# A change to a kernel

A Trainium2 kernel in raw Bass. Each change is traced through the code before it is run; then its result is given, and at the end why.

## The inputs

From the reference program:

~~~python
D_MODEL = 1024
BATCH = 1
SEQ = 256
DEPTH = 2
GRID_W = 64
CTX_LEN = 256
N_MIXERS = 2
N_HYENA = (DEPTH + N_MIXERS - 1) // N_MIXERS
N_MLSTM = DEPTH // N_MIXERS
N_SUB = 3
N_MOD = 3 * N_SUB
D_FF = 2816
NORM_EPS = 1e-6
POS_BASE = 10000.0
HY_ORDER = 2
HY_SHORT = 3
HY_EMB = 33
HY_BANDS = (HY_EMB - 1) // 2
HY_FILT_HIDDEN = 64
HY_DECAY_SLOW = -math.log(1e-2) / 1.5
HY_DECAY_FAST = -math.log(1e-2) / 0.3
ML_INNER = 2 * D_MODEL
ML_HEADS = 4
ML_HEAD_DIM = ML_INNER // ML_HEADS
ML_QKV_BLOCK = 4
ML_CONV = 3
ML_CHUNK = 64
ML_NORM_EPS = 1e-5
ML_FGATE_BIAS_LO = 3.0
ML_FGATE_BIAS_HI = 6.0
kernel_name = 'hyena_mlstm_macaron_dit'
~~~

The reference program's inputs, by name, type and shape:

~~~text
x: float32 [1, 256, 1024]
c: float32 [1, 1024]
ctx: float32 [1, 256, 1024]
c_ctx: float32 [1024]
ada_w: float32 [2, 1024, 9216]
ada_b: float32 [2, 9216]
norm_g: float32 [2, 3, 1024]
final_g: float32 [1024]
ffn_w_in: float32 [2, 2, 1024, 5632]
ffn_w_out: float32 [2, 2, 2816, 1024]
hy_w_in: float32 [1, 1024, 3072]
hy_b_in: float32 [1, 3072]
hy_conv_w: float32 [1, 3, 3072]
hy_conv_b: float32 [1, 3072]
hy_f_w1: float32 [1, 33, 64]
hy_f_b1: float32 [1, 64]
hy_f_w2: float32 [1, 64, 64]
hy_f_b2: float32 [1, 64]
hy_f_w3: float32 [1, 64, 4096]
hy_f_b3: float32 [1, 4096]
hy_f_freq: float32 [1, 2, 64]
hy_log_decay: float32 [1, 2, 2, 1024]
hy_skip: float32 [1, 2, 1024]
hy_w_out: float32 [1, 1024, 1024]
hy_b_out: float32 [1, 1024]
ml_w_up: float32 [1, 1024, 4096]
ml_conv_w: float32 [1, 3, 2048]
ml_conv_b: float32 [1, 2048]
ml_w_q: float32 [1, 512, 4, 4]
ml_w_k: float32 [1, 512, 4, 4]
ml_w_v: float32 [1, 512, 4, 4]
ml_w_gate: float32 [1, 6144, 16]
ml_b_gate: float32 [1, 16]
ml_norm_g: float32 [1, 2048]
ml_skip: float32 [1, 2048]
ml_w_down: float32 [1, 2048, 1024]
~~~

## The kernel

This version passes the check below. Parts that the changes do not touch are left out, as marked.

~~~python
import math
from contextlib import ExitStack
import numpy as np
import concourse.bass as bass
from concourse import mybir
F32 = mybir.dt.float32
F32R = mybir.dt.float32r
ALU = mybir.AluOpType
ACT = mybir.ActivationFunctionType
P = 128
D = 1024
KT = D // P
CTX = 256
LAT = 256
# ... lines 15 to 20 left out
BLK = 2048
# ... lines 22 to 24 left out
HT = DH // P
IT = INNER // P
FILT = 64
EMB = 33
BANDS = (EMB - 1) // 2
NSUB = 6
# ... lines 31 to 36 stand in the diff
G_HYIN, G_HYOUT, G_MLUP, G_MLDN = 33, 45, 115, 131
N_BLOCKS = 172
def column_places():
    at, n = {}, 0
    for name, k in (("norm_g", 48), ("final_g", 8), ("hy_b_in", 24), ("hy_conv_w", 72), ("hy_conv_b", 24),
                    ("hy_skip", 16), ("hy_b_out", 8), ("ml_conv_w", 48), ("ml_conv_b", 16), ("ml_norm_g", 16),
# ... lines 43 to 48 left out
def build(nc, dram):
    at, n_vec = column_places()
    with ExitStack() as ctx:
# ... lines 52 to 57 left out
        def over(name, shape, offset, dt=F32):
            return nc.alloc_sbuf_tensor_at(name, shape, dt, offset=offset)
        def sem(name):
            return ctx.enter_context(nc.semaphore(name))
        h = fixed("h", [P, KT, TOK])
        act_at = place[0]
# ... lines 64 to 70 left out
        ada_at = place[0]
# ... lines 72 to 83 left out
        ident = fixed("ident", [P, P])
# ... lines 85 to 94 left out
        cond_bc = over("cond_bc", [P, 2, D], ada_at)
        ada_w = over("ada_w", [P, 2, D], ada_at + 8192)
# ... lines 97 to 108 left out
        fmlp = over("fmlp", [P, 4, 256], act_at)
        fk = over("fk", [P, 2, 2, 512], act_at + 4096)
        hsq = over("hsq", [P, 3, 2, TOK], act_at + 12288)
        fsq = over("fsq", [P, 2, 2, 512], act_at + 24576)
        fk3 = over("fk3", [P, 2, 2, 512], scr_at)
        fsq3 = over("fsq3", [P, 2, 2, 512], scr_at + 8192)
        fsmall = over("fsmall", [P, 384], tmp_at)
        ada_in = [ada_raw[:, 0], ada_raw[:, 1], over("ada_in2", [P, 4, 512], w_hi_at + 4 * BLK)[:],
                  over("ada_in3", [P, 4, 512], kst_at + 16384)[:], over("ada_in4", [P, 4, 512], kst_at + 24576)[:]]
# ... lines 118 to 125 stand in the diff
        gb = over("gb", [P, KT, 2], tmp_at + 6144)
        pwb = over("pwb", [P, 2, 512], tmp_at + 4096)
        wg4 = over("wg4", [P, 3, IT, 4, 16], kst_at)
        w4 = over("w4", [P, 3, IT, 4], kst_at + 24576)
        v_tok = over("v_tok", [P, 4, INNER], kst_at)
        score = over("score", [P, HEADS, 2, TOK], scr_at)
# ... lines 132 to 135 left out
        bd = over("bd", [P, 2, HT, 3, P], ada_at)
# ... lines 137 to 139 left out
        row_c = over("row_c", [P, 2, TOK], ada_at)
        row_d = over("row_d", [P, 2, TOK], ada_at + 4096)
        row_e = over("row_e", [P, 2, TOK], ada_at + 8192)
        row_g = over("row_g", [P, 2, TOK], ada_at + 12288)
        gsum = over("gsum", [P, TOK], ada_at + 12288)
        mask = over("mask", [P, 2, P], ada_at + 14336)
        pd = [over("pd0", [P, 2, TOK], tmp_at), over("pd1", [P, 2, TOK], ada_at + 4096)]
        w_comb = over("w_comb", [P, IT, 2, 16], tmp_at + 4160)
        ht = [over(f"ht{j}", [P, KT, TOK], act_at + 16384 * j)[:, :, 0:CTX] for j in range(2)]
# ... lines 149 to 152 left out
        ps = ctx.enter_context(nc.psum_tensor("ps", [P, 8, 512], F32))
        s_const, s_tok, s_pos = sem("const_loaded"), sem("tokens_loaded"), sem("pos_loaded")
        s_mlp, s_fdft = sem("mlp_loaded"), sem("filter_dft_loaded")
        s_w3 = [sem(f"w3_loaded{u}") for u in range(4)]
        s_decay = [sem(f"decay_loaded{u}") for u in range(4)]
        s_dft, s_bdt, s_mask, s_out = sem("dft_loaded"), sem("gate_w_loaded"), sem("mask_loaded"), sem("out_stored")
        w_loaded = [sem("w_loaded0"), sem("w_loaded1")]
        w_hi_done, w_lo_done, w_used = sem("w_hi_done"), sem("w_lo_done"), sem("w_used")
        ada_loaded = [sem(f"ada_loaded{s}") for s in range(5)]
        ada_used, ada_evac, ada_cols, ada_mods = sem("ada_used"), sem("ada_evac"), sem("ada_cols"), sem("ada_mods")
        cond_zero, cond_ready = sem("cond_zero"), sem("cond_ready")
        cond_loaded, cond_rows = sem("cond_rows_loaded"), sem("cond_rows_ready")
        adaw_loaded = [sem("adaw_loaded0"), sem("adaw_loaded1")]
        adaw_used, scales_ready, gates_ready = sem("adaw_used"), sem("scales_ready"), sem("gates_ready")
        h_ready, sq_ready, ss_done, std_ready = sem("h_ready"), sem("sq_ready"), sem("ss_done"), sem("std_ready")
        rstd_ready, diag_ready, rb_ready = sem("rstd_ready"), sem("diag_ready"), sem("rb_ready")
        tn_ready, uhi_ready, u_ready = sem("tn_ready"), sem("uhi_ready"), sem("u_ready")
        sq_added, in_free = sem("sq_added"), sem("in_free")
        h_half, sq_half = sem("h_half"), sem("sq_half")
        coef_a_ready, coef_g_ready = sem("coef_a_ready"), sem("coef_g_ready")
        silu_done, mul_done = sem("silu_done"), sem("mul_done")
        in_hi, in_lo, y_done = sem("in_hi"), sem("in_lo"), sem("y_done")
# ... lines 175 to 180 stand in the diff
        masked = sem("masked")
        bd_loaded = [sem("bd_loaded0"), sem("bd_loaded1")]
        xm_ready, xc_step, xc_ready, xs_done = sem("xm_ready"), sem("xc_step"), sem("xc_ready"), sem("xs_done")
        m_done, m_evac, q_done, q_evac = sem("m_done"), sem("m_evac"), sem("q_done"), sem("q_evac")
        v_done, v_evac, gates_out = sem("v_done"), sem("v_evac"), sem("gates_out")
        sc_done, sc_evac, z_evac = sem("sc_done"), sem("sc_evac"), sem("z_evac")
        sel_done, row_act, row_dve = sem("sel_done"), sem("row_act"), sem("row_dve")
        rcol_done, rcol_ready, bc_done, a_dve, a_exp = (
            sem("rcol_done"), sem("rcol_ready"), sem("bc_done"), sem("a_dve"), sem("a_exp"))
        pt_done, pt_evac, pv_done, pv_evac, stat_done = (
            sem("pt_done"), sem("pt_evac"), sem("pv_done"), sem("pv_evac"), sem("stat_done"))
        hn_norm = sem("hn_norm")
        hn_std, hn_ready, hnt_done, ym_step, ym_ready = (
            sem("hn_std"), sem("hn_ready"), sem("hnt_done"), sem("ym_step"), sem("ym_ready"))
        out_ready = sem("out_ready")
        IN_BEFORE = [0, 11, 15, 26, 37, 45]
        OUT_BLOCKS = [G_FFN[0] + 22, G_HYOUT, G_FFN[1] + 22, G_FFN[2] + 22, G_MLDN, G_FFN[3] + 22]
        OUT_N = [NFO, 4, NFO, NFO, 8, NFO]
        NORM_BLOCKS = [0] + [g + n for g, n in zip(OUT_BLOCKS, OUT_N)]
        def ss_col(n, t, w):
            return ps[:, t:t + w, 0] if n else ps[:, 0, t:t + w]
        def spectrum_banks(u, part):
# ... lines 203 to 208 stand in the diff
        ROW = {s: i + 1 for i, s in enumerate(
            ("zero", "gsum0", "gsum1", "i0", "f0", "i1", "f1", "abs", "lf", "cum0", "cum1", "cum2", "cum3", "g",
             "max0", "max1", "max2", "max3", "m"))}
        PE_F = {s: i + 1 for i, s in enumerate(
            ["mlp0", "mlp1", "taps0_0", "taps0_1",
             "taps1_0", "im0", "re0", "taps1_1", "sums0",
# ... lines 215 to 231 left out
        R = slice(0, HEADS)
        block = ctx.enter_context(nc.Block())
        @block.sync
        def _(sp):
            def load_w(g, i=0):
                if g >= 2:
                    sp.wait_ge(w_lo_done, g - 1 + 2 * i)
                src = dram["w_stream"][g] if isinstance(i, int) else \
                    dram["w_stream"][bass.ds(g + 2 * i, 1)].rearrange("a p n -> (a p) n")
                sp.dma_start(w_raw[:, g % 2, :], src).then_inc(w_loaded[g % 2], 16)
            def load_pairs(g, n):
                with sp.Fori(0, n) as i:
                    load_w(g, i)
                    load_w(g + 1, i)
            sp.dma_start(fsmall[:], dram["fsmall"]).then_inc(s_mlp, 16)
            sp.dma_start(vec[:], dram["vec"]).then_inc(s_mlp, 16)
            def filter_unit(u):
                if u >= 2:
                    sp.wait_ge(f_pe, PE_F[f"taps{u - 2}_1"])
                    sp.wait_ge(f_act, ACT_F[f"window{u - 2}_1"])
                sp.dma_start(w3aug[0:FILT + 1, u % 2], dram["w3aug"][u]).then_inc(s_w3[u], 16)
                sp.dma_start(edecay[:, u % 2].rearrange("p d c -> p (d c)"),
                             dram["log_decay"][u].to_broadcast([P, 1024])).then_inc(s_decay[u], 16)
            filter_unit(0)
            sp.dma_start(dft_f[:], dram["dft_f"]).then_inc(s_fdft, 16)
            filter_unit(1)
            sp.dma_start(ones[:], dram["ones"]).then_inc(s_const, 16)
            sp.dma_start(ident[:], dram["ident"]).then_inc(s_const, 16)
            filter_unit(2)
            sp.dma_start(h[:], dram["tokens"]).then_inc(s_tok, 16)
            sp.dma_start(pos[:], dram["pos"]).then_inc(s_pos, 16)
# ... lines 263 to 274 stand in the diff
                sp.dma_start(wg4[:, kind], dram["wg4"][kind]).then_inc(s_bdt, 16)
            sp.dma_start(w4[:], dram["w4"]).then_inc(s_bdt, 16)
            load_pairs(49, 33)
            sp.wait_ge(adaw_used, 2 * ADA_TILES)
            sp.dma_start(bd[:, 0], dram["bd"][0]).then_inc(bd_loaded[0], 16)
            sp.dma_start(bd[:, 1], dram["bd"][1]).then_inc(bd_loaded[1], 16)
            sp.dma_start(mask[:], dram["mask"]).then_inc(s_mask, 16)
            for g in range(115, 121):
                load_w(g)
            sp.wait_ge(v_done, 4)
            sp.dma_start(bd[:, 0], dram["bd"][2]).then_inc(bd_loaded[0], 16)
            for g in range(121, 124):
                load_w(g)
            sp.wait_ge(v_done, 8)
            sp.dma_start(bd[:, 1], dram["bd"][3]).then_inc(bd_loaded[1], 16)
            load_pairs(124, 4)
            load_w(132)
            load_pairs(133, 19)
            load_w(171)
            for k in (0, KT // 2):
                sp.wait_ge(out_ready, k + KT // 2)
                sp.dma_start(dram["out"][:, k:k + KT // 2], out_sb[:, k:k + KT // 2]).then_inc(s_out, 16)
            sp.wait_ge(s_out, 32)
        @block.gpsimd
        def _(pool):
            pool.wait_ge(s_mlp, 32)
            for j in range(2 * ADA_PAIRS):
                if j >= 5:
                    pool.wait_ge(ada_used, j - 4)
                pool.dma_start(ada_in[j % 5], dram["ada_stream"][j]).then_inc(ada_loaded[j % 5], 16)
            pool.wait_ge(ada_used, 2 * ADA_PAIRS)
            pool.dma_start(cond_bc[:].rearrange("p c k -> p (c k)"),
# ... lines 307 to 318 stand in the diff
                now, rest = slice(CTX + jt * P, CTX + jt * P + P), slice(CTX + P, TOK)
                pool.wait_ge(sc_evac, hd + 1)
                if jt == 0:
                    pool.tensor_copy(h[:, it, P:CTX], score[:, hd, jt, rest])
                else:
                    pool.memset(h[:, it, 0:P], 0.0)
                pool.tensor_tensor(h[:, it, jt * P:jt * P + P], score[:, hd, jt, now], mask[:, 1],
                                   ALU.mult).then_inc(masked, 1)
# ... lines 327 to 329 left out
                pool.tensor_tensor(score[:, hd, jt, now], score[:, hd, jt, now], mask[:, 0], ALU.mult).then_inc(masked, 1)
        @block.scalar
        def _(act):
            def split_w(g, i=0):
                if g >= N_BLOCKS:
                    return
                act.wait_ge(w_loaded[g % 2], 16 * (g // 2 + 1) + 16 * i)
                if g >= 2:
                    act.wait_ge(w_used, g - 1 + 2 * i)
                act.activation(w_hi[:, g % 2, :], w_raw[:, g % 2, :], ACT.Copy).then_inc(w_hi_done, 1)
            def squares(n, cols):
# ... lines 341 to 352 left out
                if n < 6:
                    split_w(NORM_BLOCKS[n] + 1)
# ... lines 355 to 370 left out
            def ffn_in(f, cols, first_out):
                g0 = G_FFN[f]
                def step(p, i=0):
                    if p > 0 or f > 0:
                        act.wait_ge(mul_done, NFI * f + p + i)
                    act.wait_ge(w_used, g0 + 2 * p + 1 + 2 * i)
                    if p == 0:
                        split_w(g0 + 2)
                    act.activation(silu_g[:, :, cols], ps[:, 0:2, cols], ACT.Silu).then_inc(silu_done, 1)
                    if p > 0:
                        split_w(g0 + 2 * p + 2, i)
                    if p == NFI - 1:
                        first_out()
                    split_w(g0 + 2 * p + 3, i)
# ... lines 385 to 395 left out
            def out_proj(o, cols, src, first_ready):
                g0, nb = OUT_BLOCKS[o], OUT_N[o]
                def split_in(b, i=0):
                    if b < 2:
                        first_ready(act, b)
                    else:
                        act.wait_ge(w_used, g0 + b - 1 + 2 * i)
# ... lines 403 to 407 left out
                    act.activation(act_hi[:, s:s + 2, cols], src(b, i), ACT.Copy).then_inc(in_hi, 1)
# ... lines 409 to 412 left out
                def first():
# ... lines 414 to 442 left out
            def ada_copy(q):
# ... lines 444 to 446 left out
                act.activation(ada_part[:], ps[:, 4, :], ACT.Copy).then_inc(ada_evac, 1)
# ... lines 448 to 455 left out
            def spectrum_odd(u, part):
                act.wait_ge(f_pe, PE_F[f"{('re', 'im')[part]}{u}"])
                act.activation(kst[:, u // 2, 2 * part + 1, u % 2 * 512:u % 2 * 512 + 512], ps[:, spectrum_banks(u, part)[1], :],
                               ACT.Copy).then_inc(f_act, 1)
# ... lines 460 to 482 left out
            split_w(0)
            ada_copy(3)
            root(0, ALLC)
            split_w(1)
            def hidden_tiles(cols):
                return lambda b, i: hidden[:, bass.ds(2 * b + 4 * i, 2), cols]
            def ffn(f, n, cols):
                first, rest = out_proj(n, cols, hidden_tiles(cols), lambda e, b: e.wait_ge(in_free, 2 * f + b + 1))
                ffn_in(f, cols, first)
# ... lines 492 to 499 left out
            def hy_in(j, i=0):
                for t in range(2):
                    tile = 2 * j + t
                    if tile == 0:
                        act.wait_ge(pad_zero, 1)
                    if t == 0:
                        act.wait_ge(w_used, G_HYIN + j + 1 + 2 * i)
                    if j > 0:
                        act.wait_ge(conv_step, 3 * (tile - 1) + 12 * i)
# ... lines 509 to 530 stand in the diff
            rest()
            squares(2, ALLC)
            affine(2, ALLC)
            ffn(1, 2, ALLC)
            affine(3, ALLC)
            ffn(2, 3, ALLC)
            affine(4, ALLC)
            for j in range(8):
                for t in range(2):
# ... lines 540 to 542 left out
                    if t == 0:
                        act.wait_ge(w_used, G_MLUP + j + 1)
                    if j > 0:
                        act.wait_ge(v_done, 2 * j)
                    act.activation(pad[:, t, :, 1:257],
                                   ps[:, 2 * (j % 2) + t, :].rearrange("p (s n) -> p s n", s=2),
                                   ACT.Copy).then_inc(xm_ready, 1)
                if j == 0:
                    split_w(G_MLUP + 2)
                if j % 2 == 0:
                    act.wait_ge(m_done, j // 2 + 1)
                    act.activation(bd[:, j // 2 % 2, :, 0, :], ps[:, 6, :].rearrange("p (a c) -> p a c", a=HT),
                                   ACT.Copy).then_inc(m_evac, 1)
                if j > 0:
                    split_w(G_MLUP + j + 2)
# ... lines 558 to 563 left out
                for t in range(2):
                    tile = 2 * j + t
                    act.wait_ge(q_done, tile + 1)
                    act.activation(q_head[:, tile % HT, :], ps[:, 4 + t, 0:LAT], ACT.Copy).then_inc(q_evac, 1)
                for t in range(2):
                    tile = 2 * j + t
                    act.wait_ge(v_done, tile + 1)
                    act.activation(v_tok[:, :, tile * P:tile * P + P],
                                   ps[:, 6, :].rearrange("p (a c) -> p a c", a=4), ACT.Copy).then_inc(v_evac, 1)
                if j == 7:
                    split_w(G_MLUP + 10)
                    act.wait_ge(v_done, IT)
                    act.wait_ge(pad_zero, 3)
                    for g in (2, 3):
                        act.activation(gsum[32 * g:32 * g + 16, :], ps[32 * g:32 * g + 16, 7, :],
                                       ACT.Copy).then_inc(gates_out, 1)
                if j % 2:
                    act.wait_ge(sc_done, j // 2 + 1)
                    act.activation(score[:, j // 2], ps[:, 4:6, :], ACT.Copy, scale=DH ** -0.5).then_inc(sc_evac, 1)
            act.wait_ge(xs_done, IT)
            def z_step(z, split=True):
                act.wait_ge(w_used, G_MLUP + 9 + z)
                src = ps[:, 0:2, LATC] if z == 0 else ps[:, 2 + z % 2, :].rearrange("p (t n) -> p t n", t=2)
                act.activation(zs[:, 2 * z:2 * z + 2, :], src, ACT.Silu).then_inc(z_evac, 1)
                if split:
                    split_w(G_MLUP + 10 + z)
# ... lines 590 to 592 left out
            split_w(G_MLUP + 11)
# ... lines 594 to 602 left out
            act.activation(acols[:, 16:32], ps[:, 6, 16:32], ACT.Copy).then_inc(rcol_ready, 1)
# ... lines 604 to 613 left out
            def values(it):
                act.wait_ge(pv_done, it + 1)
                hd = it // 2
                act.activation(ht[it % 2][:, 2 * hd:2 * hd + 2], ps[:, 7 - 7 * (it % 2), :].rearrange("p (a n) -> p a n", a=2),
                               ACT.Copy).then_inc(pv_evac, 1)
# ... lines 619 to 630 left out
            def turned(it):
# ... lines 632 to 634 left out
                act.activation(pt[:, it % 2], ps[:, 6 - 5 * (it % 2), :].rearrange("p (a c) -> p a c", a=4),
                               ACT.Copy).then_inc(pt_evac, 1)
# ... lines 637 to 657 left out
            first, rest = out_proj(4, LATC, lambda b, i: ym[:, bass.ds(2 * b + 4 * i, 2), :],
# ... lines 659 to 668 left out
        def _(dve):
            def split_w(g, i=0):
                if g >= N_BLOCKS:
                    return
                dve.wait_ge(w_hi_done, g + 1 + 2 * i)
                dve.tensor_tensor(w_lo[:, g % 2, :], w_raw[:, g % 2, :], w_hi[:, g % 2, :].bitcast(F32),
                                  ALU.subtract).then_inc(w_lo_done, 1)
# ... lines 676 to 684 left out
            def ada_bias(q):
                dve.wait_ge(ada_cols, q + 1)
                b = vec[:, bass.ds(at["ada_b"] + 4 * q, 4)].rearrange("p (a b) -> p a b", b=1)
                dve.tensor_tensor(mods[:, bass.ds(4 * q, 4), :], ps[:, 5, 0:8].rearrange("p (a b) -> p a b", b=2),
                                  b.to_broadcast([P, 4, 2]), ALU.add).then_inc(ada_mods, 1)
            def ada_tile(c, i=0, per=4):
                s = c % 2
                dve.wait_ge(adaw_loaded[s], 16 * (c // 2 + 1) + 8 * per * i)
                if c > 0:
                    dve.wait_ge(adaw_used, 2 * c - 1 + 2 * per * i)
                for cd in range(2):
                    dve.scalar_tensor_tensor(ada_w[:, s] if cd else ada_prod[:], ada_w[:, s], 1.0, cond_bc[:, cd],
                                             ALU.mult, ALU.mult,
                                             accum_out=mod_cols[:, bass.ds(2 * (ADA_FIRST + c) + cd + 2 * per * i, 1)]
                                             ).then_inc(adaw_used, 1)
# ... lines 700 to 703 left out
            def scales(n):
                if n == 0:
                    dve.wait_ge(ada_mods, ADA_PAIRS)
                else:
                    dve.wait_ge(adaw_used, 2 * (24 * n + 16 - ADA_FIRST))
# ... lines 709 to 711 left out
                dve.scalar_tensor_tensor(coef_a[:, n], mods[:, 24 * n + 8:24 * n + 16, :], 1.0, g,
                                         ALU.add, ALU.mult).then_inc(coef_a_ready, 1)
            def gates(n):
                dve.wait_ge(adaw_used, 2 * (24 * n + 24 - ADA_FIRST))
                biased(24 * n + 16, 8).then_inc(gates_ready, 1)
                dve.wait_ge(gates_ready, n + 1)
                dve.tensor_scalar(coef_g[:, n], mods[:, 24 * n + 16:24 * n + 24, :], 1.0 if n % 3 == 1 else 0.5,
                                  None, ALU.mult).then_inc(coef_g_ready, 1)
# ... lines 720 to 724 left out
            def rms_diag(n, cols):
# ... lines 726 to 729 left out
                dve.tensor_tensor(diag[:, 0:w, :], ident[:].rearrange("p (a c) -> p a c", a=1).to_broadcast([P, w, P]),
                                  cols4[:, 1, 0:w].rearrange("p (t a) -> p t a", a=1).to_broadcast([P, w, P]),
                                  ALU.mult).then_inc(diag_ready, 1)
# ... lines 733 to 763 left out
            def add_squares(n, m, cols):
# ... lines 765 to 767 left out
                dve.tensor_tensor(sq_sum[:, cols], sq[:, 0, cols] if m == 1 else sq_sum[:, cols],
                                  sq[:, m % 2, cols], ALU.add).then_inc(sq_added, 1)
            def ffn_in(f, cols, first_out, c0=0, n_ada=0, between=None):
                g0 = G_FFN[f]
                def step(p, i=0, ada=False):
# ... lines 773 to 779 left out
                    dve.wait_ge(w_used, g0 + 2 * p + 2 + 2 * i)
                    dve.tensor_tensor(hidden[:, bass.ds(2 * p + 2 * i, 2), cols], silu_g[:, :, cols],
                                      ps[:, 2:4, cols], ALU.mult).then_inc(mul_done, 1)
# ... lines 783 to 793 left out
                first = max(inner, 1)
# ... lines 795 to 798 left out
            def out_proj(o, cols):
                g0, nb = OUT_BLOCKS[o], OUT_N[o]
                def split_in(b, src, i=0):
                    dve.wait_ge(in_hi, IN_BEFORE[o] + b + 1 + 2 * i)
                    s = 2 * (b % 2)
                    dve.tensor_tensor(act_lo[:, s:s + 2, cols], src(b, i), act_hi[:, s:s + 2, cols].bitcast(F32),
                                      ALU.subtract).then_inc(in_lo, 1)
# ... lines 806 to 815 left out
                def first():
# ... lines 817 to 847 left out
            def ffn(f, n, cols, c0=0, n_ada=0, between=None):
                first, rest = out_proj(n, cols)
# ... lines 850 to 863 left out
            for stage in range(2):
# ... lines 865 to 867 left out
                dve.tensor_scalar(X, ps[0:FILT, 2, 0:256], bias, col("f_freq", stage)[0:FILT],
                                  ALU.add, ALU.mult).then_inc(f_dve, 1)
                dve.wait_ge(f_dve, n + 1)
                dve.tensor_scalar(N, X, 1.0 / two_pi, magic, ALU.mult, ALU.add).then_inc(f_dve, 1)
                dve.wait_ge(f_dve, n + 2)
                dve.tensor_scalar(N, N, magic, None, ALU.subtract).then_inc(f_dve, 1)
                dve.wait_ge(f_dve, n + 3)
                dve.scalar_tensor_tensor(X, N, -c1, X, ALU.mult, ALU.add).then_inc(f_dve, 1)
                dve.wait_ge(f_dve, n + 4)
                dve.scalar_tensor_tensor(X, N, -c2, X, ALU.mult, ALU.add).then_inc(f_dve, 1)
                dve.wait_ge(f_dve, n + 5)
                dve.scalar_tensor_tensor(X, N, -c3, X, ALU.mult, ALU.add).then_inc(f_dve, 1)
                dve.wait_ge(f_dve, n + 6)
                dve.tensor_scalar(X, X, pi32, -pi32, ALU.min, ALU.max).then_inc(f_dve, 1)
            def taps(u, t):
# ... lines 883 to 886 left out
                dve.scalar_tensor_tensor(k[:, 1, t], ps[:, 2 * t + 1, :], col("tap_mask", t), window[:, 1, t],
                                         ALU.mult, ALU.mult).then_inc(f_dve, 1)
            def sum_diff(u):
# ... lines 890 to 893 left out
                dve.tensor_tensor(fsd[:, 1], k[:, 0], k[:, 1], ALU.subtract).then_inc(f_dve, 1)
                dve.tensor_tensor(fsd[:, 0], k[:, 0], k[:, 1], ALU.add).then_inc(f_dve, 1)
            def spectrum_out(u, part):
                dve.wait_ge(f_act, ACT_F[f"{('re', 'im')[part]}{u}"])
# ... lines 898 to 900 left out
                dve.tensor_tensor(k[:, 1], even, k[:, 1], ALU.subtract).then_inc(f_dve, 1)
            def add_taps(u):
                dve.wait_ge(f_act, ACT_F[f"squares{u}"])
                q = fsq3 if u == 3 else fsq
                dve.tensor_tensor(q[:, 0], q[:, 0], q[:, 1], ALU.add).then_inc(f_dve, 1)
                dve.wait_ge(f_dve, DVE_F[f"half{u}"])
                dve.tensor_tensor(q[:, 0, 0], q[:, 0, 0], q[:, 0, 1], ALU.add).then_inc(f_dve, 1)
            def add_token_squares(b):
                dve.wait_ge(f_act, ACT_F[f"hsq{b}"])
                dve.tensor_tensor(hsq[:, b - 1], hsq[:, b - 1], sq[:] if b == 3 else hsq[:, b], ALU.add).then_inc(f_dve, 1)
            taps(0, 0)
            taps(0, 1)
            for u in range(3):
# ... lines 914 to 918 left out
                if u == 2:
                    dve.wait_ge(s_tok, 16)
                    dve.wait_ge(s_pos, 16)
                    for m in range(KT):
                        dve.tensor_tensor(h[:, m, LATC], h[:, m, LATC], pos[:, m, :], ALU.add).then_inc(h_ready, 1)
# ... lines 924 to 931 left out
            split_w(0)
# ... lines 933 to 937 left out
            split_w(1)
            sum_diff(3)
            add_taps(3)
            def fold_filter_norm():
# ... lines 942 to 945 left out
                dve.tensor_tensor(col("hy_skip", 0, 16), col("hy_skip", 0, 16), rn, ALU.mult).then_inc(f_dve, 1)
                dve.reciprocal(rn, rn).then_inc(f_dve, 1)
                dve.wait_ge(f_dve, DVE_F["rstd"])
                for first in (at["hy_conv_w"], at["hy_conv_w"] + 24, at["hy_conv_w"] + 48, at["hy_conv_b"]):
                    w = vec[:, first + 8:first + 24]
                    last = dve.tensor_tensor(w, w, rn, ALU.mult)
# ... lines 952 to 954 left out
            split_w(G_HYIN + 1)
            dve.memset(pad[:], 0.0).then_inc(pad_zero, 1)
            def conv(dst, t, w0, wn, b0, tile, i, per, step_sem):
                def c(first):
                    return vec[:, bass.ds(first + tile + per * i, 1)]
                n = 3 * tile + 3 * per * i
                dve.tensor_scalar(dst, pad[:, t, :, 1:257], c(w0 + wn), c(b0), ALU.mult, ALU.add).then_inc(step_sem, 1)
                dve.wait_ge(step_sem, n + 1)
                dve.scalar_tensor_tensor(dst, pad[:, t, :, 0:256], c(w0), dst, ALU.mult, ALU.add).then_inc(step_sem, 1)
                dve.wait_ge(step_sem, n + 2)
                dve.scalar_tensor_tensor(dst, pad[:, t, :, 2:258], c(w0 + 2 * wn), dst,
                                         ALU.mult, ALU.add).then_inc(step_sem, 1)
            def hy_in(j, i=0):
                for t in range(2):
                    tile = 2 * j + t
                    dve.wait_ge(pad_ready, tile + 1 + 4 * i)
                    dst = hyp[:, bass.ds(tile + 4 * i, 1), :].rearrange("p a (s n) -> p (a s) n", s=2)
# ... lines 972 to 978 stand in the diff
                steps[0] += 1
                ins.then_inc(hy_step, 1)
            dve.wait_ge(f_dve, DVE_F["folded"])
            hy_in(0)
            for u in range(4):
                dve.wait_ge(k_skip, u + 1)
                k = kst[:, u // 2, 0:2, u % 2 * 512:u % 2 * 512 + 512]
                dve.tensor_tensor(k, k, ps[:, SKIP_BANKS[u], :].rearrange("p (a n) -> p a n", a=1).to_broadcast([P, 2, 512]),
                                  ALU.add).then_inc(k_folded, 1)
            gates(1)
            dve.wait_ge(coef_g_ready, 2)
            b_out = col("hy_b_out", 0, 8).rearrange("p (a b) -> p a b", b=1).to_broadcast([P, KT, 2])
            own(dve.tensor_tensor(gb[:], coef_g[:, 1], b_out, ALU.mult))
            dve.wait_ge(hy_step, steps[0])
            for m in range(KT):
                for c, cd in SEQS:
# ... lines 995 to 1003 stand in the diff
                dve.wait_ge(odd_ready, st + 1)
                dve.wait_ge(fwd_done, 2 * st + 2)
                z = zf[:, (st + 1) % 2].rearrange("p (a t) n -> p a t n", t=2)
                dve.tensor_tensor(z[:, :, 0], ps[:, 0:2, :], z[:, :, 1], ALU.add)
                dve.tensor_tensor(z[:, :, 1], ps[:, 0:2, :], z[:, :, 1], ALU.subtract).then_inc(fwd_evac, 1)
# ... lines 1009 to 1029 stand in the diff
                x = hyp[:, 8 + 8 * o + 4 * c:12 + 8 * o + 4 * c, s * 256:s * 256 + 256]
                dve.wait_ge(inv_done, st + 1)
                if st > 0:
                    dve.wait_ge(z_done, st)
                y = ps[:, inv_bank(st):inv_bank(st) + 2, :].rearrange("p b (t n) -> p (b t) n", t=2)
                dve.tensor_tensor(v, y, x, ALU.mult).then_inc(z_done, 1)
            for st in range(9):
                if st < 8:
                    butterfly(st)
                    pointwise(st)
                if 0 < st < 8:
# ... lines 1041 to 1046 stand in the diff
            split_w(G_FFN[1] + 1)
            ffn(1, 2, ALLC, c0=52, n_ada=NFI)
            norm(3, ALLC)
            split_w(G_FFN[2] + 1)
            def gate_weights():
                dve.wait_ge(s_bdt, 64)
                for kind in range(3):
                    w = w4[:, kind].rearrange("p t (j a) -> p t j a", a=1).to_broadcast([P, IT, 4, 16])
                    ins = dve.tensor_tensor(wg4[:, kind], wg4[:, kind], w, ALU.mult)
                ins.then_inc(comb_step, 1)
                dve.wait_ge(comb_step, 1)
                for kind in range(3):
                    ins = dve.tensor_tensor(wg4[:, kind, :, 0:2], wg4[:, kind, :, 0:2], wg4[:, kind, :, 2:4], ALU.add)
                ins.then_inc(comb_step, 1)
                dve.wait_ge(comb_step, 2)
                for kind in range(3):
                    ins = dve.tensor_tensor(wg4[:, kind, :, 0], wg4[:, kind, :, 0], wg4[:, kind, :, 1], ALU.add)
                ins.then_inc(comb_step, 1)
                dve.wait_ge(comb_step, 3)
                dve.tensor_tensor(w_comb[:, :, 0], wg4[:, 0, :, 0], wg4[:, 1, :, 0], ALU.add)
# ... lines 1067 to 1069 left out
            split_w(G_MLUP + 1)
            dve.memset(pad[:], 0.0).then_inc(pad_zero, 1)
            dve.memset(gsum[:], 0.0).then_inc(pad_zero, 1)
            for j in range(8):
                for t in range(2):
# ... lines 1075 to 1080 left out
                    if tile == 0:
                        split_w(G_MLUP + 2)
                if j > 0:
                    split_w(G_MLUP + j + 2)
                for t in range(2):
                    tile = 2 * j + t
                    dve.wait_ge(xc_ready, tile + 1)
                    dve.tensor_scalar(xs[:, tile, :], xc_head[:, tile % HT, LATC], col("ml_skip", tile), None,
                                      ALU.mult).then_inc(xs_done, 1)
            split_w(G_MLUP + 10)
# ... lines 1091 to 1097 left out
            for dr in range(2):
                dve.tensor_scalar(row_i[R, dr], ps[R, 4 + 2 * dr, :], col("b_gate", 2 * dr)[R], None,
                                  ALU.add).then_inc(row_dve, 1)
                dve.tensor_scalar(row_f[R, dr], ps[R, 5 + 2 * dr, :], col("b_gate", 2 * dr + 1)[R], None,
                                  ALU.add).then_inc(row_dve, 1)
            dve.wait_ge(row_dve, ROW["f1"])
            dve.scalar_tensor_tensor(row_c[R], row_f[R], -1.0, row_f[R], ALU.mult, ALU.max).then_inc(row_dve, 1)
            split_w(G_MLUP + 11)
            dve.wait_ge(row_act, 2)
            dve.scalar_tensor_tensor(row_f[R], row_f[R], 0.0, row_c[R], ALU.min, ALU.subtract).then_inc(row_dve, 1)
            def scans(out, src, second, op, steps_of):
                dve.wait_ge(row_dve, ROW[steps_of[0]] - 1)
                for dr in range(2):
                    for part, c in enumerate((slice(0, CTX), slice(CTX, TOK))):
                        def view(x):
                            return x[:, ::-1] if dr else x
                        if part == 0:
# ... lines 1115 to 1124 left out
            dve.tensor_tensor(row_g[R], row_i[R], row_d[R], ALU.subtract).then_inc(row_dve, 1)
# ... lines 1126 to 1128 left out
            dve.tensor_tensor(row_d[R], row_d[R], row_e[R], ALU.add).then_inc(row_dve, 1)
# ... lines 1130 to 1139 left out
            def inverse_std(g):
# ... lines 1141 to 1144 left out
                dve.scalar_tensor_tensor(acols[:, 176 + a:176 + b],
                                         acols[:, 64 + 2 * a:64 + 2 * b].rearrange("p (a b) -> p a b", b=2)[:, :, 0],
                                         -1.0, acols[:, 160 + a:160 + b], ALU.mult, ALU.mult).then_inc(hn_ready, 1)
            def gate_heads(g, halves):
                dve.wait_ge(z_evac, 8)
                for half in halves:
                    c0 = 8 * g + 4 * half
                    for ct in range(c0, c0 + 4):
                        dve.wait_ge(hnt_done, (ct | 1) + 1)
                        dve.scalar_tensor_tensor(ym[:, ct, :], ps[:, 2 + ct // 2 % 4, ct % 2 * 256:ct % 2 * 256 + 256],
                                                 col("ml_norm_g", ct), xs[:, ct, :], ALU.mult, ALU.add).then_inc(ym_step, 1)
                    dve.wait_ge(ym_step, c0 + 4)
                    dve.tensor_tensor(ym[:, c0:c0 + 4], ym[:, c0:c0 + 4], zs[:, c0:c0 + 4], ALU.mult).then_inc(ym_ready, 1)
            for it in range(8):
# ... lines 1159 to 1174 left out
                dve.tensor_tensor(qn[:, 1:2], qn[:, 1:2], qn_b, ALU.add).then_inc(a_dve, 1)
                dve.wait_ge(a_dve, n + 4)
                dve.scalar_tensor_tensor(rd, qn, -1.0, qn, ALU.mult, ALU.max).then_inc(a_dve, 1)
# ... lines 1178 to 1182 left out
                dve.tensor_scalar(p[:, 0, :], p[:, 0, :], rd[:, 0:1], None, ALU.mult).then_inc(a_dve, 1)
                dve.wait_ge(a_dve, n + 8)
                dve.scalar_tensor_tensor(p[:, 0, :], p[:, 1, :], rd[:, 1:2], p[:, 0, :], ALU.mult, ALU.add).then_inc(a_dve, 1)
# ... lines 1186 to 1193 left out
            first, rest = out_proj(4, LATC)
# ... lines 1195 to 1205 left out
        def _(pe):
            def keep_warm(bank, n):
                for _ in range(n):
                    mm = pe.matmul(ps[0:32, bank, 0:256], cond_pad[:, 0, :],
                                   cond_pad[:].rearrange("p k c -> p (k c)"), start=True, stop=True)
                return mm
# ... lines 1212 to 1216 left out
            def in_block(g, i, bank, cols, frees=False):
# ... lines 1218 to 1228 left out
                mm.then_inc(w_used, 1)
            def in_pair(g, cols, norm_n):
# ... lines 1231 to 1245 left out
                mm.then_inc(w_used, 1)
# ... lines 1247 to 1308 left out
            def chain(n, cols):
                pe.wait_ge(h_ready, 8 * n + 6)
                if n == 1:
                    keep_warm(5, 1).then_inc(w_used, 1)
                    skip_rows(0)
                else:
                    keep_warm(5, 3).then_inc(w_used, 1)
# ... lines 1316 to 1344 left out
            def out_proj(o, cols, between=None):
# ... lines 1346 to 1355 left out
                def step(b, i=0):
# ... lines 1357 to 1379 left out
                    mm.then_inc(w_used, 1)
# ... lines 1381 to 1399 left out
            keep_warm(7, 1)
# ... lines 1401 to 1403 left out
            keep_warm(7, 8)
# ... lines 1405 to 1407 left out
            def taps(u, t):
                if u == 0:
                    pe.wait_ge(f_act, ACT_F["sin1"])
                elif t == 0:
# ... lines 1412 to 1419 left out
            def spectrum(u, part):
                pe.wait_ge(f_dve, DVE_F[("sum", "diff")[part] + str(u)])
                if u == 0:
                    pe.wait_ge(s_fdft, 16)
                for t in range(2):
                    mm = pe.matmul(ps[:, spectrum_banks(u, part)[t], :], dft_f[:, part, t, :], fsd[:, part, t], start=True, stop=True)
                mm.then_inc(f_pe, 1)
            def sums(u):
                pe.wait_ge(f_dve, DVE_F[f"all{u}"])
                for ct in range(4):
                    c = 16 + 4 * u + ct
                    mm = pe.matmul(ps[:, 5, c:c + 1], (fsq3 if u == 3 else fsq)[:, 0, 0, ct * P:ct * P + P], col("one"),
                                   start=True, stop=True)
                mm.then_inc(f_pe, 1)
            keep_warm(7, 8)
# ... lines 1435 to 1451 left out
            keep_warm(7, 3)
            ffn_in(0, 0, ALLC)
            out_proj(0, ALLC)
            def hy_in(j, i=0):
                if j >= 2:
                    pe.wait_ge(pad_ready, 2 * j - 2 + 4 * i)
# ... lines 1458 to 1464 stand in the diff
                o, s, c = st // 4, st // 2 % 2, st % 2
                if o == 0:
# ... lines 1467 to 1508 stand in the diff
            ffn_in(1, 2, ALLC)
            out_proj(2, ALLC)
            ffn_in(2, 3, ALLC)
            out_proj(3, ALLC)
            def up(j):
# ... lines 1514 to 1577 left out
            def z_block(z, middle=None):
# ... lines 1579 to 1593 left out
                mm.then_inc(w_used, 1)
# ... lines 1595 to 1626 left out
            def turn_h(g):
                pe.wait_ge(a_exp, 16)
                pe.wait_ge(z_evac, 8)
                for ct in range(8 * g, 8 * g + 8):
                    pe.wait_ge(hn_norm, 2 * (ct // HT + 1))
                    if g == 1:
                        pe.wait_ge(ym_step, 2 * (ct // 2) - 6)
# ... lines 1634 to 1689 left out
def lay_out(x, c, ctx, c_ctx, ada_w, ada_b, norm_g, final_g, ffn_w_in, ffn_w_out, hy_w_in, hy_b_in, hy_conv_w,
# ... lines 1691 to 1705 left out
    hy_in = in_blocks(hy_w_in[0]).reshape(3, 4, P, BLK)[hy_order].reshape(12, P, BLK)
# ... lines 1707 to 1713 left out
    ada_rows = np.asarray(ada_w).transpose(0, 2, 1).reshape(-1, P, D)[ADA_FIRST:]
# ... lines 1715 to 1777 left out
def kernel(**inputs):
# ... lines 1779 to 1782 left out
    dram = {k: nc.dram_tensor(k + "_dram", a.shape, mybir.dt.from_np(a.dtype), kind="ExternalInput").ap()
            for k, a in arrays.items()}
    dram["out"] = nc.dram_tensor("out_dram", (P, KT, LAT), F32, kind="ExternalOutput").ap()
# ... lines 1786 to 1789 left out
~~~

## The check

Each version is built for the chip and then run in the instruction-level simulator with its race detector on. The run must end, and the outputs must be finite and agree with the reference within bounds. A version can fail by a data race, a semaphore race, a deadlock, NaN or inf, wrong values, a read of memory that it has not written, or a refusal by the build. The simulator fills memory that was never written with NaN and refuses most reads of bytes that still belong to an earlier tile.

## Change 1, to the kernel above

~~~diff
--- before.py
+++ after.py
@@ -31,6 +31,7 @@
 ADA_PAIRS = 4
 ADA_FIRST = 16
 ADA_TILES = 144 - ADA_FIRST
+ADA_FFN = 52
 ALLC, CTXC, LATC = slice(0, TOK), slice(0, CTX), slice(CTX, TOK)
 SEQS = ((slice(0, CTX), 0), (slice(CTX, TOK), 1))
 G_FFN = [0, 49, 82, 139]
@@ -118,8 +119,8 @@
         kst = over("kst", [P, 2, 4, D], kst_at)
         hyp = scratch
         pad = over("pad", [P, 2, 2, 258], tmp_at)
-        dft_h = over("dft_h", [P, 2, 2, P], act_at + 24576)
-        dft_i = over("dft_i", [P, 2, 2, 256], act_at + 28672)
+        dft_h = over("dft_h", [P, 2, 2, P], ada_at + 8192)
+        dft_i = over("dft_i", [P, 2, 2, 256], ada_at + 10240)
         zt = over("zt", [P, 2, 2, 512], act_at)
         zf = over("zf", [P, 2, 4, 512], act_at + 8192)
         pwa = over("pwa", [P, 2, 512], tmp_at)
@@ -175,6 +176,7 @@
         f_pe, f_act, f_dve = sem("filter_pe"), sem("filter_act"), sem("filter_dve")
         pad_zero, pad_ready, conv_step = sem("pad_zero"), sem("pad_ready"), sem("conv_step")
         t_done, t_evac, fwd_done, fwd_evac = sem("t_done"), sem("t_evac"), sem("fwd_done"), sem("fwd_evac")
+        pw_half = sem("pw_half")
         pw_done, inv_done, z_done, hy_step = sem("pw_done"), sem("inv_done"), sem("z_done"), sem("hy_step")
         comb_step = sem("comb_step")
         k_skip, k_folded, odd_ready = sem("k_skip"), sem("k_folded"), sem("odd_ready")
@@ -203,6 +205,8 @@
             return ((6, 7), (4, 0) if u == 3 else (2, 3))[part]
         def rb_bank(n):
             return 6 if n else 4
+        def turn_bank(st):
+            return 4 if st == 1 else 6
         def inv_bank(st):
             return 0 if st == 7 else 4
         SKIP_BANKS = (5, 7, 4, 6)
@@ -263,12 +267,11 @@
             filter_unit(3)
             load_w(0)
             load_w(1)
-            load_pairs(2, 22)
-            load_w(46)
-            sp.wait_ge(w_used, G_HYOUT)
+            load_pairs(2, 18)
+            sp.wait_ge(adaw_used, 2 * ADA_FFN)
             sp.dma_start(dft_h[:], dram["dft_f"]).then_inc(s_dft, 16)
             sp.dma_start(dft_i[:], dram["dft_i"]).then_inc(s_dft, 16)
-            load_w(47)
+            load_pairs(38, 5)
             load_w(48)
             sp.wait_ge(pw_done, 8)
             for kind in range(3):
@@ -307,12 +310,16 @@
                            dram["cond_rows"].to_broadcast([P, 2 * D])).then_inc(cond_loaded, 16)
             for s in range(2):
                 pool.dma_start(ada_w[:, s], dram["ada_rows"][s]).then_inc(adaw_loaded[s], 16)
-            with pool.Fori(1, ADA_TILES // 2) as q:
-                for s in range(2):
-                    pool.wait_ge(adaw_used, 4 * q - 2 + 2 * s)
-                    pool.dma_start(ada_w[:, s],
-                                   dram["ada_rows"][bass.ds(2 * q + s, 1)].rearrange("a p k -> (a p) k")
-                                   ).then_inc(adaw_loaded[s], 16)
+            def ada_rows(first, end):
+                with pool.Fori(first, end) as q:
+                    for s in range(2):
+                        pool.wait_ge(adaw_used, 4 * q - 2 + 2 * s)
+                        pool.dma_start(ada_w[:, s],
+                                       dram["ada_rows"][bass.ds(2 * q + s, 1)].rearrange("a p k -> (a p) k")
+                                       ).then_inc(adaw_loaded[s], 16)
+            ada_rows(1, ADA_FFN // 2)
+            pool.wait_ge(inv_done, 8)
+            ada_rows(ADA_FFN // 2, ADA_TILES // 2)
             pool.wait_ge(s_mask, 16)
             for it in range(8):
                 hd, jt = it // 2, it % 2
@@ -509,22 +516,33 @@
                     act.activation(pad[:, t, :, 1:257],
                                    ps[:, 2 * (j % 2) + t, :].rearrange("p (s n) -> p s n", s=2), ACT.Identity,
                                    bias=vec[:, bass.ds(at["hy_b_in"] + tile + 4 * i, 1)]).then_inc(pad_ready, 1)
-                split_w(G_HYIN + j + 2, i)
-            hy_in(0)
-            hy_in(1)
-            with act.Fori(0, 5) as i:
-                hy_in(2, i)
-                hy_in(3, i)
-            for st in range(8):
+                if j < 11:
+                    split_w(G_HYIN + j + 2, i)
+            def turned_in(st):
                 act.wait_ge(t_done, st + 1)
                 if st >= 2:
                     act.wait_ge(fwd_done, 2 * st - 2)
-                act.activation(zt[:, st % 2], ps[:, 6:8, :], ACT.Copy).then_inc(t_evac, 1)
-                act.wait_ge(fwd_done, 2 * st + 1)
+                act.activation(zt[:, st % 2], ps[:, turn_bank(st):turn_bank(st) + 2, :], ACT.Copy).then_inc(t_evac, 1)
+            hy_in(0)
+            hy_in(1)
+            with act.Fori(0, 4) as i:
+                hy_in(2, i)
+                hy_in(3, i)
+            hy_in(10)
+            act.wait_ge(w_used, G_HYIN + 12)
+            turned_in(0)
+            hy_in(11)
+            turned_in(1)
+            for st in range(8):
+                if st >= 2:
+                    turned_in(st)
+                act.wait_ge(fwd_done, 2 * st + (1 if st else 2))
                 if st >= 2:
                     act.wait_ge(inv_done, st - 1)
                 act.activation(zf[:, (st + 1) % 2].rearrange("p (a t) n -> p a t n", t=2)[:, :, 1], ps[:, 2:4, :],
                                ACT.Copy).then_inc(odd_ready, 1)
+                if st == 2:
+                    split_w(G_HYOUT + 1)
             first, rest = out_proj(1, ALLC, lambda b, i: hyp[:, 2 * b:2 * b + 2, :],
                                    lambda e, b: e.wait_ge(z_done, 7))
             first()
@@ -972,7 +990,7 @@
                     conv(dst, t, at["hy_conv_w"], 24, at["hy_conv_b"], tile, i, 4, conv_step)
                     if tile == 0:
                         split_w(G_HYIN + 2)
-                if j > 0:
+                if 0 < j < 11:
                     split_w(G_HYIN + j + 2, i)
             steps = [0]
             def own(ins):
@@ -995,9 +1013,11 @@
                     ins = dve.tensor_scalar(h[:, m, c], h[:, m, c], gb[:, m, cd:cd + 1], None, ALU.add)
             own(ins)
             hy_in(1)
-            with dve.Fori(0, 5) as i:
+            with dve.Fori(0, 4) as i:
                 hy_in(2, i)
                 hy_in(3, i)
+            hy_in(10)
+            hy_in(11)
             dve.wait_ge(conv_step, 72)
             dve.wait_ge(k_folded, 4)
             def butterfly(st):
@@ -1009,21 +1029,24 @@
             def pointwise(st):
                 o, c = st // 4, st % 2
                 z, k = zf[:, (st + 1) % 2], kst[:, o, :, c * 512:c * 512 + 512]
-                zr, zi, kr, ki = z[:, 0:2], z[:, 2:4], k[:, 0:2], k[:, 2:4]
                 if st > 0:
                     dve.wait_ge(pw_done, st)
                 if st > 1:
                     dve.wait_ge(z_done, st - 1)
                 dve.wait_ge(fwd_evac, st + 1)
-                dve.tensor_tensor(pwa[:], zi, ki, ALU.mult)
-                own(dve.tensor_tensor(pwb[:], zr, ki, ALU.mult))
-                dve.wait_ge(hy_step, steps[0])
-                own(dve.tensor_tensor(zr, zr, kr, ALU.mult))
-                own(dve.tensor_tensor(zi, zi, kr, ALU.mult))
-                dve.wait_ge(hy_step, steps[0] - 1)
-                dve.tensor_tensor(zr, zr, pwa[:], ALU.subtract)
-                dve.wait_ge(hy_step, steps[0])
-                dve.tensor_tensor(zi, zi, pwb[:], ALU.add).then_inc(pw_done, 1)
+                parts = (slice(0, 256), slice(256, 512)) if st in (0, 7) else (slice(0, 512),)
+                for part in parts:
+                    zr, zi, kr, ki = z[:, 0:2, part], z[:, 2:4, part], k[:, 0:2, part], k[:, 2:4, part]
+                    a, b = pwa[:, :, part], pwb[:, :, part]
+                    dve.tensor_tensor(a, zi, ki, ALU.mult)
+                    own(dve.tensor_tensor(b, zr, ki, ALU.mult))
+                    dve.wait_ge(hy_step, steps[0])
+                    own(dve.tensor_tensor(zr, zr, kr, ALU.mult))
+                    own(dve.tensor_tensor(zi, zi, kr, ALU.mult))
+                    dve.wait_ge(hy_step, steps[0] - 1)
+                    dve.tensor_tensor(zr, zr, a, ALU.subtract)
+                    dve.wait_ge(hy_step, steps[0])
+                    dve.tensor_tensor(zi, zi, b, ALU.add).then_inc(pw_done if part.stop == 512 else pw_half, 1)
             def gate(st):
                 o, s, c = st // 4, st // 2 % 2, st % 2
                 v = hyp[:, 4 * c:4 * c + 4, s * 256:s * 256 + 256]
@@ -1041,6 +1064,7 @@
                     gate(st - 1)
             first, rest = out_proj(1, ALLC)
             first()
+            split_w(G_HYOUT + 1)
             gate(7)
             rest()
             norm(2, ALLC)
@@ -1458,7 +1482,7 @@
                 in_block(G_HYIN + j, i, 2 * (j % 2), ALLC)
             in_pair(G_HYIN, ALLC, 1)
             skip_rows(3)
-            with pe.Fori(0, 5) as i:
+            with pe.Fori(0, 4) as i:
                 hy_in(2, i)
                 hy_in(3, i)
             def turn(st):
@@ -1467,42 +1491,61 @@
                     pe.wait_ge(conv_step, 24)
                 else:
                     pe.wait_ge(z_done, st - 3)
-                if st > 0:
+                if st > 1:
                     pe.wait_ge(t_evac, st)
-                else:
+                elif st == 0:
                     pe.wait_ge(k_folded, 4)
                 for t in range(2):
                     for ct in range(4):
                         n = slice(s * 256 + t, s * 256 + 256, 2)
-                        mm = pe.transpose(ps[:, 6 + t, ct * P:ct * P + P], hyp[:, 4 * c + ct, n], ident[:])
+                        mm = pe.transpose(ps[:, turn_bank(st) + t, ct * P:ct * P + P], hyp[:, 4 * c + ct, n], ident[:])
                 mm.then_inc(t_done, 1)
             def forward(st):
                 pe.wait_ge(t_evac, st + 1)
                 if st == 0:
                     pe.wait_ge(s_dft, 32)
-                for t in (1, 0):
-                    if st > 0 and t == 0:
+                for t in (1, 0) if st else (0, 1):
+                    if st == 0:
+                        if t == 1:
+                            pe.wait_ge(pad_ready, 24)
+                    elif t == 1:
+                        pe.wait_ge(odd_ready, st)
+                    else:
+                        if st == 1:
+                            keep_warm(5, 2)
                         pe.wait_ge(fwd_evac, st)
                     for part in range(2):
                         mm = pe.matmul(ps[:, 2 * t + part, :], dft_h[:, part, t, :], zt[:, st % 2, t, :],
                                        start=True, stop=True)
                     mm.then_inc(fwd_done, 1)
             def inverse(st):
-                pe.wait_ge(pw_done, st + 1)
+                if st in (0, 7):
+                    pe.wait_ge(pw_half, 1 if st == 0 else 2)
+                else:
+                    pe.wait_ge(pw_done, st + 1)
                 if 0 < st < 7:
                     pe.wait_ge(z_done, st)
                 for ct in range(4):
+                    if ct == 2 and st in (0, 7):
+                        pe.wait_ge(pw_done, st + 1)
                     for q in range(4):
                         mm = pe.matmul(ps[:, inv_bank(st) + ct // 2, ct % 2 * 256:ct % 2 * 256 + 256],
                                        zf[:, (st + 1) % 2, q, ct * P:ct * P + P], dft_i[:, q // 2, q % 2, :],
                                        start=q == 0, stop=q == 3)
                 mm.then_inc(inv_done, 1)
+            hy_in(10)
             turn(0)
+            turn(1)
+            hy_in(11)
+            pe.wait_ge(pad_ready, 22)
+            keep_warm(1, 2)
             for st in range(9):
-                if st < 7:
+                if 0 < st < 7:
                     turn(st + 1)
                 if st < 8:
                     forward(st)
+                if st == 1:
+                    keep_warm(5, 3)
                 if st > 0:
                     inverse(st - 1)
             out_proj(1, ALLC)
~~~

### Trace

1. The hunks in order.
 - Constant `ADA_FFN = 52`.
 - `dft_h` and `dft_i` move from `act_at + 24576/28672` to `ada_at + 8192/10240`. By the printed shapes `dft_h` is 2·2·128·4 = 2048 bytes and `dft_i` 2·2·256·4 = 4096.
 - New semaphore `pw_half`; new `turn_bank(st)`, 4 for st 1 and 6 otherwise.
 - sync: `load_pairs(2, 18)`, wait `adaw_used >= 104`, two DFT loads, `load_pairs(38, 5)`, `load_w(48)`.
 - gpsimd: the row loop is split at q = 26 with `inv_done >= 8` between.
 - scalar: `hy_in` split guarded by j < 11, loop of 4, `hy_in(10)`, `turned_in(0)`, `hy_in(11)`, `turned_in(1)`, a changed `fwd_done` wait, and `split_w(G_HYOUT + 1)` at st 2.
 - vector: the same guard and loop; `pointwise` in halves at st 0 and 7; `split_w(G_HYOUT + 1)` after `first()`.
 - tensor: loop of 4, `turn`, `forward`, `inverse`, `keep_warm` on banks 5 and 1, and a new order.

2. Weight block indices. `load_pairs(2, 18)` covers 2..37; `load_pairs(38, 5)` covers 38..47; then 48, then `load_pairs(49, 33)`. None is skipped. The slot is g % 2 and each load waits `w_lo_done >= g - 1`, so parity is kept.

3. Split indices. `hy_in(j)` splits G_HYIN + j + 2 = 35 + j. For j = 10 that is block 45 = G_HYOUT; for j = 11 it was 46, now deferred to `split_w(G_HYOUT + 1)`, once on scalar and once on vector. Scalar's `split_w(46)` waits `w_used >= 45`. Block 44 is used by `hy_in(11)`, which gives the 45th increment, issued before the stages on tensor. It follows `turned_in(2)` there, so it is met.

4. Does the deferred split starve a reader of block 46? Vector's `split_w(46)` waits `w_hi_done >= 47`, which scalar gives at st 2, before vector needs it after `first()`. Does vector `first()` need block 46? It handles `split_in` for b 0 and 1 in `act_lo`, and most of it is left out. In scalar, `split_in(b)` for b < 2 calls `first_ready`, which waits `z_done >= 7`. Vector raises z_done to 7 at `gate(6)`, in iteration st 7, ahead of `first()`. On tensor, `out_proj(1)` reads block 46 after `inverse(7)`, so no cycle shows in the printed lines.

5. Does the DFT load's wait close a cycle? `adaw_used >= 104` needs tiles 0..51 on vector, two increments each. Pool's first loop runs q = 1..25, tiles 2..51, plus the two initial loads: 52 tiles exactly. Which vector call consumes them stands in left-out lines: `ffn(1, ..., c0=52, n_ada=NFI)` starts at tile 52, so 0..51 are consumed before it. The old code loaded blocks 2..45 before the DFT loads; the new sync waits before block 38. If tiles up to 51 are consumed in `ffn(0)` (blocks up to 32), or before `hy_in`, the wait is met with block 37 already loaded.
 `gates(1)` gives a check: it waits `adaw_used >= 2·(48 − 16) = 64`, and stands before `hy_in(1)`, so at least 32 tiles come by then. `scales(2)` needs 2·(64 − 16) = 96 and belongs to `norm(2)`, after the stages. No printed `ada_tile` call stands between, and the next range starts at c0 = 52, so 52 tiles fall inside `ffn(0)`: at 4 per step, 13 steps, or 11 steps plus a rest. Nothing printed puts ada tiles within the stages.

6. Memory under the new DFT address. `ada_w` is at `ada_at + 8192`, [P, 2, 1024] fp32, two slots of 4096: slot 0 covers 8192..12287 and slot 1 12288..16383. `dft_h` occupies 8192..10239, `dft_i` 10240..14335. Writers of `ada_w` are pool's DMAs and vector's in-place product for cd = 1. After 104 increments the last in-place write is complete, and both slots' last DMAs (tiles 50, 51) were waited on by vector through `adaw_loaded`.
 Can pool refill early? The second loop at q = 26 would wait `4·26 − 2 = 102` for slot 0, but `pool.wait_ge(inv_done, 8)` stands ahead. inv_done 8 means `inverse(7)`'s last matmul is done; `dft_h`'s last read, `forward(7)`, is earlier on the same tensor queue, where matmuls complete in program order. Readers close.
 `row_e`, `row_g`, `bd`, `gsum` and `mask` overlap too, but are used in the mLSTM part, after adaw_used 256.

7. Does anybody need tiles 52 and up before inv_done 8? `gates(1)` needs 64 and `norm(2)` sits after `rest()`. `scales(2)` needs 96 ≤ 104. `gates(2)` needs 2·(72 − 16) = 112, which is above 104. If called before inv_done 8 it would hang; in vector's printed order nothing calls it before the stages, and `norm(2)` follows `gate(7)`, which waits inv_done 8. `ffn(1, c0=52)` is after that too. Pool is free to go on. No cycle.

8. Pool's later loop values: q = 26 slot 0 waits 102, slot 1 waits 104; tiles 52 and 53. The formula is unchanged. `adaw_loaded` for c = 52 needs 16·27; initial 1 + 25 loads + this one = 27. Agrees.

9. Old space `act_at + 24576..`: only `dft_h/dft_i` left it. `zf` is at `act_at + 8192`, 2·4·512·4 = 16384 bytes, ending at 24576. `zt` is 8192 at `act_at`. But `zt` is now written during `hy_in`: `turned_in(0)` comes before `hy_in(11)`. Which other data lives in `act_at + 0..8191` then? Lines 64 to 70 are left out; the name suggests the split inputs (u hi/lo) that `in_block` may read. Does `hy_in(11)`'s matmul on tensor still read them when scalar writes `zt[:, 0]`? Scalar first does `act.wait_ge(w_used, G_HYIN + 12)` = 45, which is the increment of block 44, `hy_in(11)` on tensor. `w_used` carries one increment per block: block 33 gives the 34th by `hy_in` waiting `G_HYIN + j + 1`, so j = 11 gives 45. That added wait is exactly the guard: zt's write follows the last use of the input. `zf` is first written later still: scalar's `odd_ready` copy after `fwd_done >= 2`.

10. Deadlock test for that order. Tensor: `hy_in(10)`, `turn(0)`, `turn(1)`, `hy_in(11)`. Scalar: `hy_in(10)`, wait w_used 45, `turned_in(0)`, `hy_in(11)`. `turn(0)` waits `conv_step`, 24 by the printed arm, and `k_folded >= 4`. k_folded comes from vector before `hy_in(1)`; conv_step 24 means tiles 0..7, vector j 0..3. `hy_in(11)` on tensor waits `pad_ready >= 20`, from scalar `hy_in(9)`. Block 44 needs splits: scalar's in `hy_in(9)`, vector's in its own `hy_in(9)`. Neither depends on `turned_in`.
 Scalar `hy_in(10)` waits `conv_step >= 3·19` and the next tile's `60`, from vector tiles 18 and 19, met. `split_w(45)` in `hy_in(10)` waits `w_used >= 44`: block 43, `hy_in(10)` on tensor. Met.

11. `conv_step` for `turn(1)`. st 1 is o = 0, s = 0, c = 1, so `hyp[:, 4..7]`, tiles 4..7: 24 covers it. The else arm, `z_done >= st - 3`, applies to o = 1.
 With the condition `if o == 0`, all of st 0..3 read tiles 0..7, complete at 24. For st 0 and 1 the `t_evac` wait is dropped because banks differ: 6,7 against 4,5. `turn(2)` in bank 6 waits `t_evac >= 2`, covering both.

12. Banks in the interleave. `hy_in(10)` uses banks 0,1 and `hy_in(11)` banks 2,3, from `2 * (j % 2)`. `turn(0)` writes 6,7, `turn(1)` 4,5. Earlier users of 4..7: `SKIP_BANKS` (5,7,4,6), read by vector until `k_folded` 4, which `turn(0)` waits for; `turn(1)` follows in the queue. The rb banks for norm 1 (6) precede.
 `keep_warm(1, 2)` writes bank 1 after `pad_ready >= 22`, so scalar's reads of tiles 20, 21 (banks 0,1) are complete.

13. `forward(0)`, order t = 0 then 1: t = 0 writes banks 0,1, free by `pad_ready >= 22`. t = 1 writes 2,3 after `pad_ready >= 24`. Scalar reaches pad_ready 24 in `hy_in(11)`, which needs conv_step of tiles 20, 21 only. Forward(0) needs `t_evac >= 1`, before it. fwd_done: 1 for t = 0, 2 for t = 1; scalar's `fwd_done >= 2` at st 0 reads banks 2,3. Right. Vector's butterfly waits `odd_ready >= 1`, `fwd_done >= 2`.
 fwd order for st ≥ 1: t = 1 first, waiting `odd_ready >= st`, so the copy of the prior odd half is finished; then t = 0 waits `fwd_evac >= st`. Scalar waits `2·st + 1`. Consistent.

14. `keep_warm(5, 2)` in `forward(1)`, bank 5. `turn(1)` filled 4,5; `forward(1)` first waits `t_evac >= 2`, so scalar's read is complete. `inverse(0)` then writes banks 4,5 afterwards. `keep_warm(5, 3)` at st = 1 stands between `forward(1)` and `inverse(0)`: same queue. inverse(0) writes with `start=q == 0`, so stale bits and values are overwritten. The `keep_warm` operand `cond_pad` must be live; its address is left out, though keep_warm is already used with it in `chain`, and the result is discarded.

15. `inverse` halves. st 0 waits `pw_half >= 1` and reads ct 0, 1, columns 0..255 of each q; at ct 2 waits `pw_done >= 1`. Vector's first part covers columns 0..255 of all four q rows. st 7: `pw_half` 2, then pw_done 8. The second part writes columns 256..511, disjoint. A pw_half increment is on the last `zi` add; is the `zr` subtract, with no increment, ordered ahead of the reader? Vector is a strict FIFO, and the old code likewise signalled on the last add. The Trainium skill's vector page says the next op does not start until the pipe empties, unless not held, so this rests on in-order completion: both go through one write path to different q rows.

16. Vector within `pointwise`: the second part writes `pwa`/`pwb` at columns 256..511, disjoint from the first. `hy_step` waits: a's write carries no increment, but b's does, and `hy_step >= steps[0]` follows. `zi·kr` overwrites zi after a was computed: b's wait covers. `zr − a` waits steps − 1, then `zi + b` steps. Each part counts on from the last. `pwb`/`pwa` shares `tmp_at` with `pad`: pwa [0..4096) and pwb 4096..8191; pad is 4128 bytes. Is pad still read at st 0? Vector waits `conv_step >= 72`, so the last convolution read is complete, and scalar's pad writes precede it. `gb` at 6144 is consumed before `hy_in(1)`.

17. Scalar `zf` write for st: slot (st + 1) % 2, with `inv_done >= st - 1` at st ≥ 2. That slot is last read by `inverse(st - 2)`, the (st − 1)th increment. Vector's work in that slot precedes it. Closes. `zf` slot 1 at st 0 lies at `act_at + 16384`: free after w_used 45, as in step 9, if the split inputs span up to there. Scalar's `fwd_done` at st 0 is itself later than block 44.

18. `zt[:, 1]` in `turned_in(1)`: no wait beyond t_done 2; w_used 45 was waited already. `turned_in(2)` waits `fwd_done >= 2`, covering both t of stage 0. `turn(2)` is issued at st = 1 before `forward(1)`, waits `t_evac >= 2`, which scalar gives after `hy_in(11)`. Scalar's st 0 waits fwd_done 2, no dependence on `turn(2)`.
 `turn` at 4: `z_done >= 1`, from `gate(0)`, in vector's st 1, needing `inv_done 1` by `inverse(0)` at tensor st 1. `turn(4)` is at tensor st 3. Met.

19. `s_dft >= 32` in `forward(0)`: sync loads after w block 37 and adaw 104. Sync's blocks 38..44 for `hy_in(5..11)` come after the DFT loads, so they wait on 104, which vector must give before those blocks. By step 5 this falls in `ffn(0)`.
 One remaining question is `gate(7)` and `first()` in `split_w(46)`: vector `split_w(46)` before `gate(7)` waits for `w_hi_done >= 47`, given by scalar at st 2, whose `w_raw` load of block 46 needs `w_lo_done >= 45`, block 44 split by vector earlier. Met. Sync's block 47 needs `w_lo_done >= 46`; `w_lo_done` for block 45 comes in vector's `hy_in(10)`. Vector's `w_lo` slot 0 for 46 was used by block 44, done. The final weight blocks follow.

20. Weighing. The riskiest new access is the DFT matrices placed over `ada_w`; it closes by `sp.wait_ge(adaw_used, 2 * ADA_FFN)` on one side and `pool.wait_ge(inv_done, 8)` on the other. The early `zt` write closes by `act.wait_ge(w_used, G_HYIN + 12)`. What stays open is where vector consumes tiles 0..51 and the left-out `act_at` overlays. No printed line leads to a failure, so the forecast is that the version passes.

Verdict before the run: it passes the check (chance of passing: 80 in 100).

### Result

The version passed the check. It also gave the right result on a Trainium2 chip.

## Why change 1 passed

A near version failed with a data race:

~~~text
PsumBankConflict: PSUM bank conflict (core 0): PE WRITE(ps) and the earlier Activation READ(ps) both use PSUM bank 1, partitions 0-31, and nothing orders them: the earlier instruction is Activation instruction #179 and engine PE is only synchronized with Activation instructions through #177.
Prior Instruction I-823 : ACT Activation wait:S[conv_step]>=60 out=[dt.float32@pad_92_set+517:[[1032, 128], [258, 2], [1, 256]]] in=[dt.float32@ps_set+512:[[4096, 128], [1, 512]], dt.float32@vec_57_set+77:[[492, 128], [1, 1]], 1, 0] func=ActivationFunctionType.Identity  update:S[pad_ready]++1
[cut]
~~~

From that version to this one:

~~~diff
--- before.py
+++ after.py
@@ -1507,5 +1507,6 @@
                 for t in (1, 0) if st else (0, 1):
                     if st == 0:
-                        pe.wait_ge(pad_ready, 24 if t else 22)
+                        if t == 1:
+                            pe.wait_ge(pad_ready, 24)
                     elif t == 1:
                         pe.wait_ge(odd_ready, st)
@@ -1537,4 +1538,5 @@
             turn(1)
             hy_in(11)
+            pe.wait_ge(pad_ready, 22)
             keep_warm(1, 2)
             for st in range(9):
~~~

The easiest place to break is `keep_warm(1, 2)` on tensor. It writes `ps[0:32, bank, 0:256]` in bank 1, while scalar reads both banks of `hy_in(10)`: tile 20 from bank 0 and tile 21 from bank 1. Tensor's own `hy_in(11)` waits only `pad_ready >= 2·11 − 2 = 20`, which covers tiles 0 to 19. `pe.wait_ge(pad_ready, 22)`, placed just ahead of `keep_warm(1, 2)`, covers tiles 20 and 21.

The near version had that wait only inside `forward(0)`, as `24 if t else 22`, after the warm-up. Its message names a PE write and an earlier Activation read in bank 1, partitions 0-31. The read waits `conv_step>=60`, which is 3·(21 − 1), hence tile 21, and updates `pad_ready`; PE was synchronized only through #177, while the read is #179.

Moving the wait also covers the `t == 0` matmuls of `forward(0)` in banks 0 and 1, which come later on the same queue; `t == 1` keeps its wait for 24.

The deciding rule, in the message and on the skill's PSUM page, is that two engines must be ordered per bank and quadrant. The page says that two engines on one bank and quadrant at the same time raise a hardware error; no chip run of the near version is shown.

The trace in hindsight. The forecast was right. Step 12 decided it: `pad_ready >= 22` completes scalar's reads of banks 0 and 1 before `keep_warm(1, 2)`.

Step 6 is false in "and `mask` overlap too", taken of the new DFT address: `dft_i` ends at `ada_at` + 14335 and `mask` starts at 14336. Step 13 is false in "needs conv_step of tiles 20, 21 only": scalar's `hy_in(11)` also waits `w_used` for 33 + 11 + 1 = 45. Step 5 is false in "The old code loaded blocks 2..45 before the DFT loads": the old `load_w(46)` stood ahead of them too, so it was 2..46. Step 11 is false in "For st 0 and 1 the `t_evac` wait is dropped": only st 1 had one to drop, since st 0 waited `k_folded` before and after. None of these changes the verdict.

Step 5 (where tiles 0 to 51 are consumed), step 9 (what lies at `act_at`, one `w_used` per block) and step 14 (`cond_pad`) rested on left-out lines. The pass settles, for the simulator, that none of these faults; the chip run gave the right result too.

To carry over. When warm-up matmuls are added on tensor, check that the target PSUM bank's last reader on another engine is waited for before the warm-up itself, not merely before the next useful matmul.
